# A change to a kernel

A Trainium2 kernel in Tile. Each change is traced through the code before it is run; then its result is given, and at the end why.

## The inputs

From the reference program:

~~~python
D_MODEL = 2048
BATCH = 1
SEQ = 512
DEPTH = 1
CHUNK = 64
PLE_DIM = 256
D_MIX = D_MODEL
RET_WIDTH = D_MIX // 2
DIFF_WIDTH = D_MIX - RET_WIDTH
RET_HEADS = 8
RET_DV = RET_WIDTH // RET_HEADS
RET_DK = RET_DV // 2
DIFF_HEADS = 8
DIFF_DV = DIFF_WIDTH // DIFF_HEADS
DIFF_DH = DIFF_DV // 2
Q_BLOCK = 128
ROPE_BASE = 10000.0
EPS = 1e-6
RET_Q_COLS = RET_HEADS * RET_DK
RET_K_COLS = RET_HEADS * RET_DK
RET_V_COLS = RET_WIDTH
RET_G_COLS = RET_WIDTH
DIFF_Q_COLS = DIFF_HEADS * 2 * DIFF_DH
DIFF_K_COLS = DIFF_HEADS * 2 * DIFF_DH
DIFF_V_COLS = DIFF_WIDTH
DIFF_G_COLS = DIFF_WIDTH
D_IN = RET_Q_COLS + RET_K_COLS + RET_V_COLS + RET_G_COLS + DIFF_Q_COLS + DIFF_K_COLS + DIFF_V_COLS + DIFF_G_COLS
kernel_name = 'hybrid_retention_diffattn_layer'
F32 = jnp.float32
_first_inputs = setup_inputs
_narrow_inputs = setup_inputs
~~~

The reference program's inputs, by name, type and shape:

~~~text
x: float32 [1, 512, 2048]
p: float32 [1, 1, 512, 256]
attn_norm: float32 [1, 2048]
w_in: float32 [1, 2048, 7168]
ret_gn: float32 [1, 1024]
diff_qn: float32 [1, 64]
diff_kn: float32 [1, 64]
diff_lq1: float32 [1, 64]
diff_lk1: float32 [1, 64]
diff_lq2: float32 [1, 64]
diff_lk2: float32 [1, 64]
diff_subln: float32 [1, 128]
w_out: float32 [1, 2048, 2048]
ple_norm: float32 [1, 2048]
w_ple_gate: float32 [1, 2048, 2048]
w_ple_proj: float32 [1, 256, 2048]
~~~

## The kernel

This version passes the check below.

~~~python
from collections import deque
from contextlib import ExitStack
import numpy as np
import concourse.bass as bass
import concourse.tile as tile
from concourse import mybir
from concourse.masks import make_identity
from concourse._compat import with_exitstack
F32 = mybir.dt.float32
F32R = mybir.dt.float32r
AF = mybir.ActivationFunctionType
ALU = mybir.AluOpType
AX = mybir.AxisListType
P = 128
S = 512
D = 2048
KB = D // P
EPS = 1e-6
CW = 256
OFF_RQ, OFF_RK, OFF_RV, OFF_RG = 0, 512, 1024, 2048
OFF_DQ, OFF_DK, OFF_DV, OFF_DG = 3072, 4096, 5120, 6144
NEG = -1.0e30
def f(ap):
    return ap.bitcast(F32)
@with_exitstack
def tile_layer(
    ctx: ExitStack,
    tc: tile.TileContext,
    xT: bass.AP,
    pT: bass.AP,
    w_in: bass.AP,
    w_out: bass.AP,
    w_gate: bass.AP,
    w_proj: bass.AP,
    cols: bass.AP,
    lams: bass.AP,
    cosT: bass.AP,
    sinT: bass.AP,
    decay: bass.AP,
    outT: bass.AP,
):
    nc = tc.nc
    PSUM = bass.MemoryType.PSUM
    const = ctx.enter_context(tc.tile_pool(name="const", bufs=1))
    upool = ctx.enter_context(tc.tile_pool(name="upool", bufs=1))
    wpool = ctx.enter_context(tc.tile_pool(name="wpool", bufs=4))
    onp = ctx.enter_context(tc.tile_pool(name="onp", bufs=1))
    tmp = ctx.enter_context(tc.tile_pool(name="tmp", bufs=2))
    small = ctx.enter_context(tc.tile_pool(name="small", bufs=4))
    ps = ctx.enter_context(tc.tile_pool(name="ps", bufs=1, space=PSUM))
    def bank(tag, bufs, name):
        return ps.tile([P, S], F32, tag=tag, name=name, bufs=bufs)
    nc.scalar.preload_act_table_set("natural_log_exp_and_others")
    ident = const.tile([P, P], F32, name="ident")
    make_identity(nc, ident)
    ones = const.tile([P, P], F32R, name="ones")
    nc.vector.memset(f(ones), 1.0)
    bd = const.tile([P, P], F32R, name="bd")
    nc.vector.memset(f(bd), 0.0)
    nc.vector.memset(f(bd)[0:64, 0:64], 1.0)
    nc.vector.memset(f(bd)[64:128, 64:128], 1.0)
    ct = const.tile([P, 43], F32, name="ct")
    nc.scalar.dma_start(ct, cols)
    g_attn, g_ple, g_ret = ct[:, 0:16], ct[:, 16:32], ct[:, 32:40]
    g_dk = ct[:, 41:42]
    lt = const.tile([P, 4, 64], F32, name="lt")
    nc.scalar.dma_start(lt, lams)
    g_dq = const.tile([P, 1], F32, name="g_dq")
    nc.vector.tensor_scalar(g_dq, ct[:, 40:41], 0.125, None, ALU.mult)
    g_sub = const.tile([P, 1], F32, name="g_sub")
    nc.vector.tensor_scalar(g_sub, ct[:, 42:43], 0.8, None, ALU.mult)
    lsum = const.tile([P, 2], F32, name="lsum")
    lpr = const.tile([P, 2, 64], F32, name="lpr")
    nc.vector.tensor_tensor(lpr[:, 0, :], lt[:, 0, :], lt[:, 1, :], ALU.mult)
    nc.vector.tensor_tensor(lpr[:, 1, :], lt[:, 2, :], lt[:, 3, :], ALU.mult)
    nc.vector.tensor_reduce(lsum, lpr, AX.X, ALU.add)
    lexp = const.tile([P, 2], F32, name="lexp")
    nc.scalar.activation(lexp, lsum, AF.Exp)
    lam = const.tile([P, 1], F32, name="lam")
    nc.vector.tensor_tensor(lam, lexp[:, 0:1], lexp[:, 1:2], ALU.subtract)
    nc.vector.tensor_scalar(lam, lam, 0.2, None, ALU.add)
    coef = const.tile([P, 2], F32, name="coef")
    labs = const.tile([P, 1], F32, name="labs")
    nc.vector.scalar_tensor_tensor(labs, lam, -1.0, lam, ALU.mult, ALU.max)
    nc.vector.tensor_scalar(labs, labs, 1.0, None, ALU.max)
    nc.vector.reciprocal(coef[:, 0:1], labs)
    nc.vector.scalar_tensor_tensor(coef[:, 1:2], lam, -1.0, coef[:, 0:1], ALU.mult, ALU.mult)
    eps_d = const.tile([P, 1], F32, name="eps_d")
    nc.vector.tensor_scalar(eps_d, coef[:, 0:1], coef[:, 0:1], EPS, ALU.mult, ALU.mult)
    nc.vector.tensor_scalar(eps_d, eps_d, 2.0**-62, None, ALU.max)
    thr = const.tile([P, 1], F32, name="thr")
    nc.vector.tensor_scalar(thr, coef[:, 0:1], 0.5, 2.0**64, ALU.min, ALU.mult)
    nc.vector.tensor_scalar(thr, thr, thr, None, ALU.mult)
    def split(hi, lo, src, gain=None):
        if gain is None:
            nc.scalar.activation(hi, src, AF.Copy)
            nc.vector.tensor_tensor(lo, src, f(hi), ALU.subtract)
        else:
            nc.scalar.activation(hi, src, AF.Copy, scale=gain)
            nc.vector.scalar_tensor_tensor(lo, src, gain, f(hi), ALU.mult, ALU.subtract)
    def mm3(out, ah, al, bh, bl, start, stop):
        nc.tensor.matmul(out, lhsT=ah, rhs=bh, start=start, stop=False, skip_group_check=True)
        nc.tensor.matmul(out, lhsT=ah, rhs=bl, start=False, stop=False, skip_group_check=True)
        nc.tensor.matmul(out, lhsT=al, rhs=bh, start=False, stop=stop, skip_group_check=True)
    def wchunk(wd, n0, nk, name, first=False):
        wv = wd.rearrange("(kb p) n -> p kb n", p=P)
        for k0 in range(0, nk, 4):
            kn = min(4, nk - k0)
            with tc.high_priority():
                raw = wpool.tile([P, 4, CW], F32, tag="wraw", name=f"wr_{name}_{k0}", bufs=2)
                step = 2 if first and k0 == 0 else kn
                for s in range(0, kn, step):
                    nc.sync.dma_start(raw[:, s:s + step, :], wv[:, k0 + s:k0 + s + step, n0:n0 + CW])
            for s in range(0, kn, 2):
                with tc.high_priority():
                    wh = wpool.tile([P, 2, CW], F32R, tag="whi", name=f"wh_{name}_{k0 + s}")
                    wl = wpool.tile([P, 2, CW], F32R, tag="wlo", name=f"wl_{name}_{k0 + s}")
                    split(wh, wl, raw[:, s:s + 2, :])
                yield k0 + s, wh, wl
    steps = deque()
    def run(job):
        for _ in job:
            if steps:
                step = steps.popleft()
                if step is not None:
                    step()
    def flush():
        while steps:
            step = steps.popleft()
            if step is not None:
                step()
    def proj_fm(wd, n0, nk, mh, ml, name, done, tag=("acc", 4), first=False):
        acc = [bank(*tag, f"acc_{name}_{j}") for j in range(2)]
        for k0, wh, wl in wchunk(wd, n0, nk, name, first):
            for s in range(2):
                k = k0 + s
                for j in range(2):
                    c = slice(j * P, (j + 1) * P)
                    mm3(acc[j], wh[:, s, c], wl[:, s, c], mh[k], ml[k], k == 0, k == nk - 1)
            if k0 + 2 < nk:
                yield
        done(acc)
        yield
    u_hi, u_lo = [], []
    rcol = const.tile([P, 4], F32, name="rcol")
    R1 = const.tile([P, S], F32, name="R1")
    def proj_v(n0, pool, name, done, first=False):
        acc = [bank("acc", 4, f"acc_{name}_{j}") for j in range(2)]
        for k0, wh, wl in wchunk(w_in, n0, KB, name, first):
            for s in range(2):
                k = k0 + s
                for t in range(4):
                    c = slice(t * P, (t + 1) * P)
                    o = acc[t // 2][:, (t % 2) * CW:(t % 2 + 1) * CW]
                    mm3(o, u_hi[k][:, c], u_lo[k][:, c], wh[:, s, :], wl[:, s, :],
                        k == 0 and t % 2 == 0, k == KB - 1)
            if k0 + 2 < KB:
                yield
        vh = pool.tile([P, 4, CW], F32R, tag="vh", name=f"vh_{name}")
        vl = pool.tile([P, 4, CW], F32R, tag="vl", name=f"vl_{name}")
        for t in range(4):
            o = acc[t // 2][:, (t % 2) * CW:(t % 2 + 1) * CW]
            split(vh[:, t, :], vl[:, t, :], o, rcol[:, t:t + 1])
        done(vh, vl)
        yield
    def rsqrt(y, z, ss, scale):
        nc.scalar.activation(y, ss, AF.Ln, scale=scale)
        nc.scalar.activation(y, y, AF.Exp, scale=-0.5)
        nc.scalar.activation(z, y, AF.Square)
        nc.vector.scalar_tensor_tensor(z, ss, -0.5 * scale, z, ALU.mult, ALU.mult)
    with ExitStack() as st:
        xp = st.enter_context(tc.tile_pool(name="xp", bufs=1))
        ssum = xp.tile([P, S], F32, name="ssum")
        for k in range(KB):
            xt = xp.tile([P, S], F32, tag=f"xt{k}", name=f"xt{k}")
            nc.scalar.dma_start(xt, xT[k * P:(k + 1) * P, :])
            uh = upool.tile([P, S], F32R, tag=f"uh{k}", name=f"uh{k}")
            ul = upool.tile([P, S], F32R, tag=f"ul{k}", name=f"ul{k}")
            split(uh, ul, xt, g_attn[:, k:k + 1])
            u_hi.append(uh)
            u_lo.append(ul)
            sq = ssum if k == 0 else tmp.tile([P, S], F32, tag="sq", name=f"xsq{k}")
            nc.scalar.activation(sq, xt, AF.Square)
            if k:
                nc.vector.tensor_tensor(ssum, ssum, sq, ALU.add)
        sh = tmp.tile([P, S], F32R, tag="hi", name="s1h", bufs=1)
        sl = tmp.tile([P, S], F32R, tag="lo", name="s1l", bufs=1)
        split(sh, sl, ssum)
    def row_norm():
        def rms_inv(out, src, a, y, z):
            nc.vector.tensor_scalar(a, src, 1.0 / D, EPS, ALU.mult, ALU.add)
            rsqrt(y, z, a, 1.0)
            nc.vector.scalar_tensor_tensor(out, z, 1.5, y, ALU.add, ALU.mult)
        pc = bank("tp", 1, "rc_ps")
        for t in range(4):
            c = slice(t * P, (t + 1) * P)
            nc.tensor.matmul(pc[:, 2 * t:2 * t + 2], lhsT=sh[:, c], rhs=ones[:, 0:2],
                             start=True, stop=False, skip_group_check=True)
            nc.tensor.matmul(pc[:, 2 * t:2 * t + 2], lhsT=sl[:, c], rhs=ones[:, 0:2],
                             start=False, stop=True, skip_group_check=True)
        pr = bank("o", 1, "r1_ps")
        nc.tensor.matmul(pr, lhsT=ones, rhs=sh, start=True, stop=False)
        nc.tensor.matmul(pr, lhsT=ones, rhs=sl, start=False, stop=True)
        rms_inv(rcol, pc[:, 0:8].rearrange("p (t two) -> p t two", two=2)[:, :, 0],
                *(small.tile([P, 4], F32, tag="sts", name=f"rc{i}") for i in range(3)))
        rms_inv(R1, pr, tmp.tile([P, S], F32, tag="t0", name="r1a"),
                tmp.tile([P, S], F32, tag="y", name="r1y", bufs=1),
                tmp.tile([P, S], F32, tag="sq", name="r1z"))
    def squares(src, eps, name, pool=tmp, bufs=1):
        sq = pool.tile([P, S], F32, tag="sq", name=f"sq_{name}", bufs=2)
        nc.scalar.activation(sq, src, AF.Square)
        sh = pool.tile([P, S], F32R, tag="hi", name=f"sqh_{name}", bufs=bufs)
        sl = pool.tile([P, S], F32R, tag="lo", name=f"sql_{name}", bufs=bufs)
        nc.vector.tensor_scalar(sh, sq, eps, None, ALU.add)
        nc.vector.scalar_tensor_tensor(sl, sq, eps, f(sh), ALU.add, ALU.subtract)
        return sq, sh, sl
    def normed(t, sq, sel, width, tag, name, cut=None):
        z, sh, sl = sq
        ss = bank(tag, 1, f"ss_{name}")
        nc.tensor.matmul(ss, lhsT=sel, rhs=sh, start=True, stop=False)
        nc.tensor.matmul(ss, lhsT=sel, rhs=sl, start=False, stop=True)
        y = tmp.tile([P, S], F32, tag="y", name=f"y_{name}", bufs=1)
        rsqrt(y, z, ss, 1.0 / width)
        if cut is not None:
            nc.vector.scalar_tensor_tensor(y, ss, cut, y, ALU.is_lt, ALU.mult)
        nc.vector.tensor_tensor(t, t, y, ALU.mult)
        nc.vector.scalar_tensor_tensor(t, z, 1.5, t, ALU.add, ALU.mult)
    on_d = [onp.tile([P, S], F32, tag=f"ond{h}", name=f"ond{h}") for h in range(8)]
    A0, A1 = slice(0, 64), slice(64, 128)
    with ExitStack() as st:
        dp = st.enter_context(tc.tile_pool(name="dp", bufs=2))
        def stack_q(t, h):
            qa = dp.tile([P, S], F32R, tag="qa", name=f"qa{h}")
            qb = dp.tile([P, S], F32R, tag="qb", name=f"qb{h}")
            nc.scalar.activation(qa[A0], t[A0], AF.Copy, scale=g_dq[A0])
            nc.scalar.activation(qb[A1], t[A1], AF.Copy, scale=g_dq[A1])
            nc.vector.scalar_tensor_tensor(qa[A1], t[A0], g_dq[A0], f(qa)[A0], ALU.mult, ALU.subtract)
            nc.vector.scalar_tensor_tensor(qb[A0], t[A1], g_dq[A1], f(qb)[A1], ALU.mult, ALU.subtract)
            return qa, qb
        def stack_k(t, h):
            k0 = dp.tile([P, S], F32R, tag="k0", name=f"k0{h}")
            k1 = dp.tile([P, S], F32R, tag="k1", name=f"k1{h}")
            kl = dp.tile([P, S], F32R, tag="kl", name=f"kl{h}")
            nc.scalar.activation(k0[A0], t[A0], AF.Copy, scale=g_dk[A0])
            nc.scalar.activation(k1[A1], t[A1], AF.Copy, scale=g_dk[A1])
            nc.vector.tensor_copy(k0[A1], f(k0)[A0])
            nc.vector.tensor_copy(k1[A0], f(k1)[A1])
            nc.vector.scalar_tensor_tensor(kl[A0], t[A0], g_dk[A0], f(k0)[A0], ALU.mult, ALU.subtract)
            nc.vector.scalar_tensor_tensor(kl[A1], t[A1], g_dk[A1], f(k1)[A1], ALU.mult, ALU.subtract)
            return k0, k1, kl
        def diff_steps(h, pair):
            own = {}
            j = h % 2
            def scores(b):
                qa, qb = pair["q", j]
                k0, k1, kl = pair["k", j]
                L = (b + 1) * P
                c = slice(b * P, (b + 1) * P)
                sts = small.tile([P, 4], F32, tag="sts", name=f"sts{h}_{b}")
                pt = [dp.tile([P, S], F32, tag=f"p{i}", name=f"p{i}_{h}_{b}") for i in range(2)]
                for i, (qs, ks, half) in enumerate(((qa, k0, A0), (qb, k1, A1))):
                    sc = bank("sc", 2, f"sc{h}_{b}_{i}")
                    nc.tensor.matmul(sc[:, :L], lhsT=qs[:, c], rhs=ks[:, :L], start=True, stop=False)
                    nc.tensor.matmul(sc[:, :L], lhsT=qs[half, c], rhs=kl[half, :L], start=False, stop=True)
                    nc.vector.memset(sc[A0, L - 64:L], NEG)
                    nc.vector.tensor_reduce(sts[:, i:i + 1], sc[:, :L], AX.X, ALU.max, negate=True)
                    nc.scalar.activation(pt[i][:, :L], sc[:, :L], AF.Exp, bias=sts[:, i:i + 1],
                                         accum_out=sts[:, 2 + i:3 + i])
                rs = small.tile([P, 2], F32, tag="rs", name=f"rs{h}_{b}")
                nc.vector.reciprocal(rs, sts[:, 2:4])
                nc.vector.tensor_tensor(rs, rs, coef, ALU.mult)
                nc.scalar.activation(pt[0][:, :L], pt[0][:, :L], AF.Copy, scale=rs[:, 0:1])
                nc.vector.scalar_tensor_tensor(pt[0][:, :L], pt[1][:, :L], rs[:, 1:2], pt[0][:, :L],
                                               ALU.mult, ALU.add)
                own[b] = pt[0]
            def turn(b):
                if b == 0:
                    own["ath"] = dp.tile([P, 13 * P], F32R, tag="ath", name=f"ath{h}")
                    own["atl"] = dp.tile([P, 13 * P], F32R, tag="atl", name=f"atl{h}")
                L = (b + 1) * P
                tr = bank("tp", 1, f"tr{h}_{b}")
                for kb in range(b + 1):
                    nc.tensor.transpose(tr[:, kb * P:(kb + 1) * P], own[b][:, kb * P:(kb + 1) * P], ident)
                trv = tr[:, :L].rearrange("p (k q) -> p k q", q=P)
                hv, lv = (own[n].rearrange("p (x q) -> p x q", q=P)[:, b:b + 3 * b + 1:3, :]
                          for n in ("ath", "atl"))
                split(hv, lv, trv)
            def values():
                vh, vl = pair["v"]
                o = bank("o", 1, f"od{h}")
                hc = slice(j * P, (j + 1) * P)
                for kb in range(4):
                    c = slice((kb * 3 + kb) * P, (kb * 3 + 4) * P)
                    mm3(o[:, kb * P:], vh[:, kb, hc], vl[:, kb, hc], own["ath"][:, c], own["atl"][:, c],
                        kb == 0, kb == 3)
                nc.scalar.activation(on_d[h], o, AF.Copy)
                own["sq"] = squares(on_d[h], eps_d, f"d{h}", dp, 2)
            def norm():
                normed(on_d[h], own["sq"], ones, P, ("tp", "o")[j], f"d{h}", cut=thr)
            return scores, turn, values, norm
        def pair_jobs(hp):
            pair = {}
            def v_done(vh, vl):
                pair["v"] = vh, vl
            def qk_done(which, stack):
                def done(acc):
                    pre = []
                    for j in range(2):
                        t = tmp.tile([P, S], F32, tag="t0", name=f"t0_{which}{hp}_{j}")
                        nc.vector.tensor_tensor(t, acc[j], R1, ALU.mult)
                        pre.append(t)
                    sqs = [squares(pre[0], EPS, f"{which}{hp}_0")]
                    def step(j):
                        if j:
                            sqs.append(squares(pre[1], EPS, f"{which}{hp}_1"))
                        normed(pre[j], sqs[j], bd, 64, ("tp", "o")[j], f"{which}{hp}_{j}")
                        pair[which, j] = stack(pre[j], 2 * hp + j)
                    steps.extend([None, lambda: step(0), lambda: step(1)])
                    if which == "k":
                        queue_heads()
                return done
            def queue_heads():
                (sa, ta, va, na), (sb, tb, vb, nb) = (diff_steps(2 * hp + j, pair) for j in range(2))
                def both(*fs):
                    return lambda: [g(*x) for g, *x in fs]
                steps.extend([None, None, lambda: sa(0), lambda: sb(0)])
                for b in range(1, 4):
                    steps.extend([both((ta, b - 1), (sa, b)), both((tb, b - 1), (sb, b))])
                steps.extend([lambda: ta(3), lambda: tb(3), va, vb, na, nb])
            return (lambda first: proj_v(OFF_DV + hp * CW, dp, f"dv{hp}", v_done, first),
                    lambda first: proj_fm(w_in, OFF_DQ + hp * CW, KB, u_hi, u_lo, f"dq{hp}",
                                          qk_done("q", stack_q), ("sc", 2) if first else ("acc", 4), first),
                    lambda first: proj_fm(w_in, OFF_DK + hp * CW, KB, u_hi, u_lo, f"dk{hp}",
                                          qk_done("k", stack_k)))
        for hp in range(4):
            jv, jq, jk = pair_jobs(hp)
            if hp == 0:
                a, b = jv(True), jq(True)
                for i in range(KB // 2):
                    if i == KB // 2 - 1:
                        row_norm()
                    next(a)
                    next(b)
                run(jk(False))
            else:
                run(jq(False))
                run(jk(False))
                run(jv(False))
        ahead = []
        for off, name in ((OFF_RQ, "rq0"), (OFF_RK, "rk0")):
            run(proj_fm(w_in, off, KB, u_hi, u_lo, name, ahead.append))
        flush()
    onr_pool = ctx.enter_context(tc.tile_pool(name="onr", bufs=1))
    on_r = [onr_pool.tile([P, S], F32, tag=f"onr{h}", name=f"onr{h}") for h in range(8)]
    with ExitStack() as st:
        rp = st.enter_context(tc.tile_pool(name="rp", bufs=2))
        rc = st.enter_context(tc.tile_pool(name="rc", bufs=1))
        cr = rc.tile([P, S], F32, name="cr")
        sr = rc.tile([P, S], F32, name="sr")
        nc.sync.dma_start(cr, cosT)
        nc.sync.dma_start(sr, sinT)
        nc.vector.tensor_tensor(cr, cr, R1, ALU.mult)
        nc.vector.tensor_tensor(sr, sr, R1, ALU.mult)
        def rope(acc, name):
            zs = tmp.tile([P, S], F32, tag="sq", name=f"zs_{name}")
            t = tmp.tile([P, S], F32, tag="t0", name=f"rt_{name}")
            for a in range(4):
                b = a ^ 1
                nc.scalar.activation(zs[32 * a:32 * a + 32], acc[32 * b:32 * b + 32], AF.Copy)
            nc.vector.tensor_tensor(t, acc, cr, ALU.mult)
            nc.vector.tensor_tensor(zs, zs, sr, ALU.mult)
            nc.vector.tensor_tensor(t, t, zs, ALU.add)
            return t
        def ret_steps(h, qkv):
            own = {}
            (qd, ql, half), ks = qkv["q", h], qkv["k", h]
            vh, vl = qkv["v"]
            hc = slice((h % 2) * P, (h % 2 + 1) * P)
            def scores(k0):
                if k0 == 0:
                    own["dec"] = rp.tile([P, S], F32, tag="dec", name=f"dec{h}")
                    nc.sync.dma_start(own["dec"], decay[h])
                for kb in (k0, k0 + 1):
                    N = S - kb * P
                    c = slice(kb * P, (kb + 1) * P)
                    sc = bank("sc", 2, f"rs{h}_{kb}")
                    nc.tensor.matmul(sc[:, :N], lhsT=ks[:, c], rhs=qd[:, kb * P:], start=True, stop=False)
                    nc.tensor.matmul(sc[:, :N], lhsT=ks[half, c], rhs=ql[half, kb * P:], start=False, stop=True)
                    sf = rp.tile([P, S], F32, tag="sf", name=f"sf{h}_{kb}")
                    sh = rp.tile([P, S], F32R, tag="sh", name=f"sh{h}_{kb}")
                    sl = rp.tile([P, S], F32R, tag="sl", name=f"sl{h}_{kb}")
                    nc.vector.tensor_tensor(sf[:, :N], sc[:, :N], own["dec"][:, :N], ALU.mult)
                    split(sh[:, :N], sl[:, :N], sf[:, :N])
                    own[kb] = sh, sl
            def values(k0):
                if k0 == 0:
                    own["o"] = bank("o", 1, f"or{h}")
                o = own["o"]
                for kb in (k0, k0 + 1):
                    N = S - kb * P
                    sh, sl = own[kb]
                    mm3(o[:, kb * P:], vh[:, kb, hc], vl[:, kb, hc], sh[:, :N], sl[:, :N], kb == 0, kb == 3)
                if k0:
                    nc.scalar.activation(on_r[h], o, AF.Copy)
                    own["sq"] = squares(on_r[h], EPS, f"r{h}")
            def norm():
                normed(on_r[h], own["sq"], ones, P, "tp", f"r{h}")
            return scores, values, norm
        pending = []
        def queue_ret(h, qkv):
            s, v, n = ret_steps(h, qkv)
            last = pending.pop() if pending else None
            def first():
                if last:
                    last[0](2)
                s(0)
            def second():
                if last:
                    last[1]()
            def third():
                v(0)
                s(2)
            steps.extend([first, second, third, None])
            pending.append((v, n))
        for g in range(2):
            qkv = {}
            def q_done(acc, g=g, qkv=qkv):
                for j in range(2):
                    t = rope(acc[j], f"q{g}_{j}")
                    ql = rc.tile([P, S], F32R, tag=f"ql{j}", name=f"ql{g}_{j}")
                    for i, (half, oth) in enumerate(((A0, A1), (A1, A0))):
                        qd = rc.tile([P, S], F32R, tag=f"qd{j}{i}", name=f"qd{g}_{j}{i}")
                        nc.scalar.activation(qd[half], t[half], AF.Copy)
                        nc.vector.tensor_copy(qd[oth], f(qd)[half])
                        nc.vector.tensor_tensor(ql[half], t[half], f(qd)[half], ALU.subtract)
                        qkv["q", 4 * g + 2 * j + i] = qd, ql, half
            def k_done(acc, g=g, qkv=qkv):
                for j in range(2):
                    t = rope(acc[j], f"k{g}_{j}")
                    for i, (half, oth) in enumerate(((A0, A1), (A1, A0))):
                        ks = rc.tile([P, S], F32R, tag=f"ks{j}{i}", name=f"ks{g}_{j}{i}")
                        nc.scalar.activation(ks[half], t[half], AF.Copy)
                        nc.vector.tensor_tensor(ks[oth], t[half], f(ks)[half], ALU.subtract)
                        qkv["k", 4 * g + 2 * j + i] = ks
            if g == 0:
                q_done(ahead[0])
                k_done(ahead[1])
            else:
                run(proj_fm(w_in, OFF_RQ + g * CW, KB, u_hi, u_lo, f"rq{g}", q_done))
                run(proj_fm(w_in, OFF_RK + g * CW, KB, u_hi, u_lo, f"rk{g}", k_done))
            for hp in range(2 * g, 2 * g + 2):
                def v_done(vh, vl, hp=hp, qkv=qkv):
                    mine = {**qkv, "v": (vh, vl)}
                    steps.append(None)
                    queue_ret(2 * hp, mine)
                    queue_ret(2 * hp + 1, mine)
                run(proj_v(OFF_RV + hp * CW, rp, f"rv{hp}", v_done))
        v, n = pending.pop()
        steps.extend([lambda: v(2), None, n])
        ahead = []
        for i in range(2):
            run(proj_fm(w_in, OFF_DG + i * CW, KB, u_hi, u_lo, f"g8_{i}", ahead.append))
        flush()
    mixp = ctx.enter_context(tc.tile_pool(name="mixp", bufs=1))
    m_hi, m_lo = [None] * KB, [None] * KB
    def gates(off, on, gain, base, ahead=()):
        def gate(n, ag):
            for j in range(2):
                h = 2 * n + j
                g = tmp.tile([P, S], F32, tag="t0", name=f"g{base}_{h}")
                nc.vector.tensor_tensor(g, ag[j], R1, ALU.mult)
                nc.scalar.activation(g, g, AF.Silu)
                nc.vector.scalar_tensor_tensor(g, on[h], gain(h), g, ALU.mult, ALU.mult)
                b = base + h
                m_hi[b] = mixp.tile([P, S], F32R, tag=f"mh{b}", name=f"mh{b}")
                m_lo[b] = mixp.tile([P, S], F32R, tag=f"ml{b}", name=f"ml{b}")
                split(m_hi[b], m_lo[b], g)
        for n in range(4):
            if n < len(ahead):
                gate(n, ahead[n])
            else:
                run(proj_fm(w_in, off + n * CW, KB, u_hi, u_lo, f"g{base}_{n}",
                            lambda acc, n=n: gate(n, acc)))
    gates(OFF_DG, on_d, lambda h: g_sub, 8, ahead)
    gates(OFF_RG, on_r, lambda h: g_ret[:, h:h + 1], 0)
    h_hi, h_lo, h_sb = [], [], []
    ssum = small.tile([P, S], F32, name="ssum2", bufs=1)
    def residual(n, ao):
        for j in range(2):
            b = 2 * n + j
            pool, tag = (onp, f"ond{b}") if b < 8 else (onr_pool, f"onr{b - 8}")
            ht = pool.tile([P, S], F32, tag=tag, name=f"h{b}")
            nc.scalar.dma_start(ht, xT[b * P:(b + 1) * P, :])
            nc.vector.tensor_tensor(ht, ao[j], ht, ALU.add)
            hh = upool.tile([P, S], F32R, tag=f"uh{b}", name=f"hh{b}")
            hl = upool.tile([P, S], F32R, tag=f"ul{b}", name=f"hl{b}")
            split(hh, hl, ht, g_ple[:, b:b + 1])
            sq = ssum if b == 0 else tmp.tile([P, S], F32, tag="sq", name=f"hsq{b}")
            nc.scalar.activation(sq, ht, AF.Square)
            if b:
                nc.vector.tensor_tensor(ssum, ssum, sq, ALU.add)
            h_hi.append(hh)
            h_lo.append(hl)
            h_sb.append(ht)
    for n in range(8):
        run(proj_fm(w_out, n * CW, KB, m_hi, m_lo, f"o{n}", lambda acc, n=n: residual(n, acc)))
    p_hi, p_lo = [], []
    for k in range(2):
        pt = tmp.tile([P, S], F32, tag="t0", name=f"pt{k}")
        nc.scalar.dma_start(pt, pT[k * P:(k + 1) * P, :])
        ph = mixp.tile([P, S], F32R, tag=f"mh{8 + k}", name=f"ph{k}")
        pl = mixp.tile([P, S], F32R, tag=f"ml{8 + k}", name=f"pl{k}")
        split(ph, pl, pt)
        p_hi.append(ph)
        p_lo.append(pl)
    sh = tmp.tile([P, S], F32R, tag="hi", name="s2h", bufs=1)
    sl = tmp.tile([P, S], F32R, tag="lo", name="s2l", bufs=1)
    split(sh, sl, ssum)
    pr = bank("tp", 1, "r2_ps")
    nc.tensor.matmul(pr, lhsT=ones, rhs=sh, start=True, stop=False)
    nc.tensor.matmul(pr, lhsT=ones, rhs=sl, start=False, stop=True)
    a2 = tmp.tile([P, S], F32, tag="t0", name="a2")
    nc.vector.tensor_scalar(a2, pr, 1.0 / D, EPS, ALU.mult, ALU.add)
    y2 = tmp.tile([P, S], F32, tag="y", name="y2", bufs=1)
    z2 = tmp.tile([P, S], F32, tag="sq", name="z2")
    nc.scalar.preload_act_table_set("natural_log_exp_and_others")
    rsqrt(y2, z2, a2, 1.0)
    nc.vector.scalar_tensor_tensor(R1, z2, 1.5, y2, ALU.add, ALU.mult)
    def output(n, ag):
        pp = [bank("sc", 2, f"pp{n}_{j}") for j in range(2)]
        for k0, wh, wl in wchunk(w_proj, n * CW, 2, f"pp{n}"):
            for k in range(2):
                for j in range(2):
                    c = slice(j * P, (j + 1) * P)
                    mm3(pp[j], wh[:, k, c], wl[:, k, c], p_hi[k], p_lo[k], k == 0, k == 1)
        for j in range(2):
            b = 2 * n + j
            g = tmp.tile([P, S], F32, tag="t0", name=f"fg{b}")
            nc.vector.tensor_tensor(g, ag[j], R1, ALU.mult)
            nc.scalar.activation(g, g, AF.Sigmoid)
            nc.vector.tensor_tensor(g, pp[j], g, ALU.mult)
            nc.vector.tensor_tensor(h_sb[b], h_sb[b], g, ALU.add)
            nc.sync.dma_start(outT[b * P:(b + 1) * P, :], h_sb[b])
    for n in range(8):
        run(proj_fm(w_gate, n * CW, KB, h_hi, h_lo, f"pg{n}", lambda acc, n=n: output(n, acc)))
def _tables():
    pos = np.arange(S, dtype=np.float32)
    inv = np.float32(10000.0) ** (-np.arange(32, dtype=np.float32) / np.float32(32))
    ang = (pos[:, None] * inv[None, :].astype(np.float32)).astype(np.float32)
    cos, sin = np.cos(ang).T, np.sin(ang).T
    cosT = np.concatenate([cos, cos, cos, cos], 0).astype(np.float32)
    sinT = np.concatenate([-sin, sin, -sin, sin], 0).astype(np.float32)
    j = np.arange(P)[:, None]
    i = np.arange(S)[None, :]
    lg = np.log1p(-np.exp2(-5.0 - np.arange(8)))
    dec = np.exp(np.abs(i - j)[None] * lg[:, None, None]) * 64.0 ** -0.5
    dec = np.where((j // 64 <= i // 64)[None], dec, 0.0).astype(np.float32)
    return np.ascontiguousarray(cosT), np.ascontiguousarray(sinT), np.ascontiguousarray(dec)
def kernel(**inputs):
    import concourse.bacc as _bacc
    from concourse.bass_utils import run_bass_kernel_spmd as _run
    a = {n: np.asarray(v) for n, v in inputs.items()}
    def blocks(v):
        return v.reshape(-1, P).T
    def twice(v):
        return np.concatenate([v, v]).reshape(P, 1)
    cols = np.concatenate(
        [blocks(a["attn_norm"][0]), blocks(a["ple_norm"][0]), blocks(a["ret_gn"][0]),
         twice(a["diff_qn"][0]), twice(a["diff_kn"][0]), a["diff_subln"][0].reshape(P, 1)], 1)
    lams = np.stack([a["diff_lq1"][0], a["diff_lk1"][0], a["diff_lq2"][0], a["diff_lk2"][0]])
    lams = np.broadcast_to(lams[None], (P, 4, 64))
    cosT, sinT, dec = _tables()
    arrays = {
        "xT": a["x"][0].T, "pT": a["p"][0, 0].T, "w_in": a["w_in"][0], "w_out": a["w_out"][0],
        "w_gate": a["w_ple_gate"][0], "w_proj": a["w_ple_proj"][0],
        "cols": cols, "lams": lams, "cosT": cosT, "sinT": sinT, "decay": dec,
    }
    arrays = {n: np.ascontiguousarray(v) for n, v in arrays.items()}
    nc = _bacc.Bacc("TRN2", target_bir_lowering=False, num_devices=1)
    args = [
        nc.dram_tensor(n, v.shape, mybir.dt.from_np(v.dtype), kind="ExternalInput").ap()
        for n, v in arrays.items()
    ]
    args.append(nc.dram_tensor("outT", (D, S), F32, kind="ExternalOutput").ap())
    with tile.TileContext(nc) as tc:
        tile_layer(tc, *args)
    r = _run(nc, [arrays], core_ids=[0])
    return np.ascontiguousarray(r.results[0]["outT"].T).reshape(1, S, D)
~~~

## The check

Each version is built for the chip and then run in the instruction-level simulator with its race detector on. The run must end, and the outputs must be finite and agree with the reference within bounds. A version can fail by a data race, a semaphore race, a deadlock, NaN or inf, wrong values, a read of memory that it has not written, or a refusal by the build. The simulator fills memory that was never written with NaN and refuses most reads of bytes that still belong to an earlier tile. Tile gives a tile its slot at its first write; tiles of one tag take their slots in the order in which the code first writes them, while other ready work may be reordered; a deadlock over slots is found when the kernel is built. The race detector takes semaphore waits and drains, with what follows from them, as order. Queue order serves between TensorE's matmuls and transposes, except in the row-tile case below; on another engine it does not order a compute instruction's write after an earlier compute instruction's read, whatever the distance. It also counts as data races, when nothing orders them, two engines on one PSUM bank and 32-partition quadrant, reads included; two matmuls from different row tiles of one tiling mode into one bank and quadrant; and two Pool instructions in which different Q7 cores both read or both write the same 16 partitions, the cores being counted from each operand's start partition. A wait on an engine's compute instruction covers its earlier compute instructions. Most reads of SBUF or PSUM bytes last written under another tensor's name are refused, padding included.

## Change 1, to the kernel above

~~~diff
--- before.py
+++ after.py
@@ -60,11 +60,11 @@
     nc.vector.memset(f(bd)[0:64, 0:64], 1.0)
     nc.vector.memset(f(bd)[64:128, 64:128], 1.0)
     ct = const.tile([P, 43], F32, name="ct")
-    nc.scalar.dma_start(ct, cols)
+    nc.sync.dma_start(ct, cols)
     g_attn, g_ple, g_ret = ct[:, 0:16], ct[:, 16:32], ct[:, 32:40]
     g_dk = ct[:, 41:42]
     lt = const.tile([P, 4, 64], F32, name="lt")
-    nc.scalar.dma_start(lt, lams)
+    nc.gpsimd.dma_start(lt, lams)
     g_dq = const.tile([P, 1], F32, name="g_dq")
     nc.vector.tensor_scalar(g_dq, ct[:, 40:41], 0.125, None, ALU.mult)
     g_sub = const.tile([P, 1], F32, name="g_sub")
@@ -144,8 +144,8 @@
     u_hi, u_lo = [], []
     rcol = const.tile([P, 4], F32, name="rcol")
     R1 = const.tile([P, S], F32, name="R1")
-    def proj_v(n0, pool, name, done, first=False):
-        acc = [bank("acc", 4, f"acc_{name}_{j}") for j in range(2)]
+    def proj_v(n0, name, done, tag=("acc", 4), first=False):
+        acc = [bank(*tag, f"acc_{name}_{j}") for j in range(2)]
         for k0, wh, wl in wchunk(w_in, n0, KB, name, first):
             for s in range(2):
                 k = k0 + s
@@ -156,41 +156,28 @@
                         k == 0 and t % 2 == 0, k == KB - 1)
             if k0 + 2 < KB:
                 yield
+        done(acc)
+        yield
+    def split_v(acc, pool, name):
         vh = pool.tile([P, 4, CW], F32R, tag="vh", name=f"vh_{name}")
         vl = pool.tile([P, 4, CW], F32R, tag="vl", name=f"vl_{name}")
         for t in range(4):
             o = acc[t // 2][:, (t % 2) * CW:(t % 2 + 1) * CW]
             split(vh[:, t, :], vl[:, t, :], o, rcol[:, t:t + 1])
-        done(vh, vl)
-        yield
+        return vh, vl
     def rsqrt(y, z, ss, scale):
         nc.scalar.activation(y, ss, AF.Ln, scale=scale)
         nc.scalar.activation(y, y, AF.Exp, scale=-0.5)
         nc.scalar.activation(z, y, AF.Square)
         nc.vector.scalar_tensor_tensor(z, ss, -0.5 * scale, z, ALU.mult, ALU.mult)
-    with ExitStack() as st:
-        xp = st.enter_context(tc.tile_pool(name="xp", bufs=1))
-        ssum = xp.tile([P, S], F32, name="ssum")
-        for k in range(KB):
-            xt = xp.tile([P, S], F32, tag=f"xt{k}", name=f"xt{k}")
-            nc.scalar.dma_start(xt, xT[k * P:(k + 1) * P, :])
-            uh = upool.tile([P, S], F32R, tag=f"uh{k}", name=f"uh{k}")
-            ul = upool.tile([P, S], F32R, tag=f"ul{k}", name=f"ul{k}")
-            split(uh, ul, xt, g_attn[:, k:k + 1])
-            u_hi.append(uh)
-            u_lo.append(ul)
-            sq = ssum if k == 0 else tmp.tile([P, S], F32, tag="sq", name=f"xsq{k}")
-            nc.scalar.activation(sq, xt, AF.Square)
-            if k:
-                nc.vector.tensor_tensor(ssum, ssum, sq, ALU.add)
-        sh = tmp.tile([P, S], F32R, tag="hi", name="s1h", bufs=1)
-        sl = tmp.tile([P, S], F32R, tag="lo", name="s1l", bufs=1)
-        split(sh, sl, ssum)
-    def row_norm():
+    def row_norm(ssum):
         def rms_inv(out, src, a, y, z):
             nc.vector.tensor_scalar(a, src, 1.0 / D, EPS, ALU.mult, ALU.add)
             rsqrt(y, z, a, 1.0)
             nc.vector.scalar_tensor_tensor(out, z, 1.5, y, ALU.add, ALU.mult)
+        sh = tmp.tile([P, S], F32R, tag="hi", name="s1h", bufs=1)
+        sl = tmp.tile([P, S], F32R, tag="lo", name="s1l", bufs=1)
+        split(sh, sl, ssum)
         pc = bank("tp", 1, "rc_ps")
         for t in range(4):
             c = slice(t * P, (t + 1) * P)
@@ -225,6 +212,32 @@
             nc.vector.scalar_tensor_tensor(y, ss, cut, y, ALU.is_lt, ALU.mult)
         nc.vector.tensor_tensor(t, t, y, ALU.mult)
         nc.vector.scalar_tensor_tensor(t, z, 1.5, t, ALU.add, ALU.mult)
+    with ExitStack() as st:
+        xp = st.enter_context(tc.tile_pool(name="xp", bufs=1))
+        ssum = xp.tile([P, S], F32, name="ssum")
+        def load_x(k):
+            with tc.high_priority():
+                xt = xp.tile([P, S], F32, tag=f"xt{k}", name=f"xt{k}")
+                nc.sync.dma_start(xt, xT[k * P:(k + 1) * P, :])
+                uh = upool.tile([P, S], F32R, tag=f"uh{k}", name=f"uh{k}")
+                ul = upool.tile([P, S], F32R, tag=f"ul{k}", name=f"ul{k}")
+                split(uh, ul, xt, g_attn[:, k:k + 1])
+            u_hi.append(uh)
+            u_lo.append(ul)
+            sq = ssum if k == 0 else tmp.tile([P, S], F32, tag="sq", name=f"xsq{k}")
+            nc.scalar.activation(sq, xt, AF.Square)
+            if k:
+                nc.vector.tensor_tensor(ssum, ssum, sq, ALU.add)
+        start = []
+        a = proj_v(OFF_DV, "dv0", start.append, first=True)
+        b = proj_fm(w_in, OFF_DQ, KB, u_hi, u_lo, "dq0", start.append, ("sc", 2), True)
+        for i in range(KB // 2):
+            load_x(2 * i)
+            load_x(2 * i + 1)
+            if i == KB // 2 - 1:
+                row_norm(ssum)
+            next(a)
+            next(b)
     on_d = [onp.tile([P, S], F32, tag=f"ond{h}", name=f"ond{h}") for h in range(8)]
     A0, A1 = slice(0, 64), slice(64, 128)
     with ExitStack() as st:
@@ -258,13 +271,20 @@
                 c = slice(b * P, (b + 1) * P)
                 sts = small.tile([P, 4], F32, tag="sts", name=f"sts{h}_{b}")
                 pt = [dp.tile([P, S], F32, tag=f"p{i}", name=f"p{i}_{h}_{b}") for i in range(2)]
+                if b < 2:
+                    sc = bank("sc", 2, f"sc{h}_{b}")
+                    sc = [sc[:, i * 256:i * 256 + L] for i in range(2)]
+                else:
+                    sc = [bank("sc", 2, f"sc{h}_{b}_{i}")[:, :L] for i in range(2)]
                 for i, (qs, ks, half) in enumerate(((qa, k0, A0), (qb, k1, A1))):
-                    sc = bank("sc", 2, f"sc{h}_{b}_{i}")
-                    nc.tensor.matmul(sc[:, :L], lhsT=qs[:, c], rhs=ks[:, :L], start=True, stop=False)
-                    nc.tensor.matmul(sc[:, :L], lhsT=qs[half, c], rhs=kl[half, :L], start=False, stop=True)
-                    nc.vector.memset(sc[A0, L - 64:L], NEG)
-                    nc.vector.tensor_reduce(sts[:, i:i + 1], sc[:, :L], AX.X, ALU.max, negate=True)
-                    nc.scalar.activation(pt[i][:, :L], sc[:, :L], AF.Exp, bias=sts[:, i:i + 1],
+                    nc.tensor.matmul(sc[i], lhsT=qs[:, c], rhs=ks[:, :L], start=True, stop=False,
+                                     skip_group_check=True)
+                    nc.tensor.matmul(sc[i], lhsT=qs[half, c], rhs=kl[half, :L], start=False, stop=True,
+                                     skip_group_check=True)
+                for i in range(2):
+                    nc.vector.memset(sc[i][A0, L - 64:L], NEG)
+                    nc.vector.tensor_reduce(sts[:, i:i + 1], sc[i], AX.X, ALU.max, negate=True)
+                    nc.scalar.activation(pt[i][:, :L], sc[i], AF.Exp, bias=sts[:, i:i + 1],
                                          accum_out=sts[:, 2 + i:3 + i])
                 rs = small.tile([P, 2], F32, tag="rs", name=f"rs{h}_{b}")
                 nc.vector.reciprocal(rs, sts[:, 2:4])
@@ -300,8 +320,8 @@
             return scores, turn, values, norm
         def pair_jobs(hp):
             pair = {}
-            def v_done(vh, vl):
-                pair["v"] = vh, vl
+            def v_done(acc):
+                pair["v"] = split_v(acc, dp, f"dv{hp}")
             def qk_done(which, stack):
                 def done(acc):
                     pre = []
@@ -315,7 +335,7 @@
                             sqs.append(squares(pre[1], EPS, f"{which}{hp}_1"))
                         normed(pre[j], sqs[j], bd, 64, ("tp", "o")[j], f"{which}{hp}_{j}")
                         pair[which, j] = stack(pre[j], 2 * hp + j)
-                    steps.extend([None, lambda: step(0), lambda: step(1)])
+                    steps.extend([None, None, lambda: step(0), lambda: step(1)])
                     if which == "k":
                         queue_heads()
                 return done
@@ -327,28 +347,21 @@
                 for b in range(1, 4):
                     steps.extend([both((ta, b - 1), (sa, b)), both((tb, b - 1), (sb, b))])
                 steps.extend([lambda: ta(3), lambda: tb(3), va, vb, na, nb])
-            return (lambda first: proj_v(OFF_DV + hp * CW, dp, f"dv{hp}", v_done, first),
-                    lambda first: proj_fm(w_in, OFF_DQ + hp * CW, KB, u_hi, u_lo, f"dq{hp}",
-                                          qk_done("q", stack_q), ("sc", 2) if first else ("acc", 4), first),
-                    lambda first: proj_fm(w_in, OFF_DK + hp * CW, KB, u_hi, u_lo, f"dk{hp}",
-                                          qk_done("k", stack_k)))
+            return v_done, qk_done("q", stack_q), qk_done("k", stack_k)
         for hp in range(4):
-            jv, jq, jk = pair_jobs(hp)
+            v_done, q_done, k_done = pair_jobs(hp)
             if hp == 0:
-                a, b = jv(True), jq(True)
-                for i in range(KB // 2):
-                    if i == KB // 2 - 1:
-                        row_norm()
-                    next(a)
-                    next(b)
-                run(jk(False))
+                v_done(start[0])
+                q_done(start[1])
             else:
-                run(jq(False))
-                run(jk(False))
-                run(jv(False))
+                run(proj_fm(w_in, OFF_DQ + hp * CW, KB, u_hi, u_lo, f"dq{hp}", q_done))
+            run(proj_fm(w_in, OFF_DK + hp * CW, KB, u_hi, u_lo, f"dk{hp}", k_done))
+            if hp:
+                run(proj_v(OFF_DV + hp * CW, f"dv{hp}", v_done))
         ahead = []
         for off, name in ((OFF_RQ, "rq0"), (OFF_RK, "rk0")):
             run(proj_fm(w_in, off, KB, u_hi, u_lo, name, ahead.append))
+        run(proj_v(OFF_RV, "rv0", ahead.append, ("sc", 2)))
         flush()
     onr_pool = ctx.enter_context(tc.tile_pool(name="onr", bufs=1))
     on_r = [onr_pool.tile([P, S], F32, tag=f"onr{h}", name=f"onr{h}") for h in range(8)]
@@ -449,12 +462,15 @@
                 run(proj_fm(w_in, OFF_RQ + g * CW, KB, u_hi, u_lo, f"rq{g}", q_done))
                 run(proj_fm(w_in, OFF_RK + g * CW, KB, u_hi, u_lo, f"rk{g}", k_done))
             for hp in range(2 * g, 2 * g + 2):
-                def v_done(vh, vl, hp=hp, qkv=qkv):
-                    mine = {**qkv, "v": (vh, vl)}
+                def v_done(acc, hp=hp, qkv=qkv):
+                    mine = {**qkv, "v": split_v(acc, rp, f"rv{hp}")}
                     steps.append(None)
                     queue_ret(2 * hp, mine)
                     queue_ret(2 * hp + 1, mine)
-                run(proj_v(OFF_RV + hp * CW, rp, f"rv{hp}", v_done))
+                if hp == 0:
+                    v_done(ahead[2])
+                else:
+                    run(proj_v(OFF_RV + hp * CW, f"rv{hp}", v_done))
         v, n = pending.pop()
         steps.extend([lambda: v(2), None, n])
         ahead = []
~~~

### Trace

1. Hunks in order.
- `ct` loads from the sync queue, `lt` from gpsimd; both are plain fp32 copies.
- `proj_v` takes a PSUM tag and hands `acc` to `done`; the split moves into `split_v` (tags vh, vl).
- The x load block moves down; the split of `ssum` moves into `row_norm(ssum)` (tags hi, lo).
- New start block: `load_x` is interleaved with dv0 (tag acc) and dq0 (tag sc), with `xp` open.
- `scores`: for b<2 both halves share one sc bank at columns 0 and 256; all matmuls are written before the softmax.
- `v_done` calls `split_v`; `qk_done` queues one more `None`.
- The job loop is rewritten; rv0 is projected early into `("sc", 2)` before `flush()`.
- Retention hp 0 uses `ahead[2]`.

2. PSUM tags: acc 4, sc 2, tp 1, o 1, which is 8 banks. No tag is added.

3. Start block. On trip i, `load_x(2i)` and `load_x(2i+1)` precede `next(a)`, which reads `u_hi[k0+s]` with k0=2i. The lists hold those entries by then. On trip 7, `row_norm` writes `rcol` and `R1`, and the eighth `next` runs `done(acc)`, so `start` = [dv0, dq0]. `split_v` and `q_done` come later in program order and read written `rcol` and `R1`. dq0's two sc tiles are read in `q_done` at once and released.

4. Shared sc bank for b<2. The order is i=0 start, i=0 accumulate, i=1 start, i=1 accumulate. The Trainium skill's page "PSUM — Partial Sum Buffer" states that a first matmul clears the written bits of the bank and not the data. Group 0 is finished before group 1 starts, so its values survive. For b=1, L=256 gives columns 0:256 and 256:512, inside the 512 of the bank. The K=64 matmuls from partitions 0:64 and 64:128 now target one bank, with only a full K=128 matmul between them. The same page warns that different row tiles may not write one bank at once and that software must order them. Nothing in the code puts a wait between them, so a bank conflict is open at run time. It matters only if the build succeeds.

5. Step queue counts. Each `run` pops one step per yield: 7 yields inside the loop plus one after `done`, so 8, with `done` executed before the eighth pop. A q job pushes 4 steps (None, None, step0, step1). A k job pushes 4 plus the heads: 4 + 6 + 6 = 16, so 20 in total. The head list H1..H16 is: None, None, sa0, sb0, (ta0,sa1), (tb0,sb1), (ta1,sa2), (tb1,sb2), (ta2,sa3), (tb2,sb3), ta3, tb3, va, vb, na, nb.
- hp0: `q_done` gives 4. dk0 pops these 4 in its first 7 yields; done pushes 20, one pop leaves 19.
- hp1 dq1: 7 pops leave 12, +4 is 16, one pop leaves 15. dk1: 8, +20, one pop leaves 27. dv1: 8 pops leave 19.
- hp2 and hp3 start from 19 and end at 19 in the same way.

So after dv3 the queue holds 19 of k3's 20 entries: None, step0, step1, H1..H16.

6. The `pair` dictionary. After dv(hp), the k steps and heads run during the next jobs, and `pair["v"]` is already set. For hp1, the q1 steps sit behind 11 older entries after dq1's last pop. dk1 pops 8 and leaves 3 old entries (vb, na, nb) plus the 4 q steps, and dv1 consumes these 7 plus one None. Head 0's va ran in dk1 and vb runs on dv1's first pop, both before `v_done` of dv1 asks for new vh and vl slots (bufs 2). The Python keys exist when they are read.

7. Tail of the diff section.
- rq0 pops 8: None, step0, step1, H1, H2, H3 (sa0), H4 (sb0), H5 (ta0, sa1).
- rk0 pops 8: H6..H13, which includes the last scores, `(tb2,sb3)` at H10, then ta3, tb3, va.
- rv0 starts with only vb, na, nb left.

Question: does any `scores` step need an sc bank after rv0 takes both? rv0's acc tiles are first written in its first chunk. The remaining steps use `bank("o", 1, ...)` for vb, and tp and o for na and nb. All sc tiles of the diff scores are written earlier and released by their Exp. The sc suspicion closes in this section.

8. The o tag: va writes od6 and copies it out; vb writes od7 and copies it out; nb takes o after that. The squares use `dp` with bufs 2 for hi and lo, so va and vb each hold one until na and nb. No cycle forms here.

9. Held banks entering retention: acc×4 (rq0, rk0) and sc×2 (rv0). `q_done(ahead[0])` and `k_done(ahead[1])` release acc; `v_done(ahead[2])` splits rv0 and releases sc before any `rs` tile. Their destinations are in rc and rp, opened after `dp` closes. Closing `dp` needs vb, na and nb, none of which needs acc or sc.

10. Retention queue. `v_done` for hp0 pushes 9 entries: None, 4 for head 0, 4 for head 1. rv1 pops 7 (None, f0, s0, t0, None, f1, s1), done pushes 9, and one pop takes t1. That leaves 10: None, None, and heads 2 and 3. rq1 pops 7 (None, None, f2, s2, t2, None, f3); then `q_done` for g=1 runs.

Question: is a bufs=1 `qd`/`ql` tile still read after its tag is rewritten? `rc` has bufs=1. Head 3 uses `qd0_11` and `ql0_1`. Its `third` step calls `s(2)`, which reads `qd[:, kb*P:]` and `ql[half, ...]`. t3 has not been popped: the queue still holds s3, t3, None when `q_done(g=1)` writes tags `ql1` and `qd11`. In the passing version rv0 ran here too and the count was the same: rv0 pushed 9 and popped 1 to leave 8; rv1 popped 7 to leave 1, pushed 9 and popped 1 to leave 9. rq1's 7 pops then started from one None: None, f2, s2, t2, None, f3, s3. So t3 also came after `q_done` there, and the late read alone does not show a fault.

11. What is new is s3 after `q_done`. s3 is `last[1]()`, the norm of head 2. Its squares were written in f3 through `squares(on_r[2], EPS, ...)`: an `sq` tile with tag sq, bufs 2, held until `normed` reads z. `q_done` ropes write `zs_q1_0` and `zs_q1_1` on tag sq, so one slot remains for them. `zs_q1_0` is released after rope 0's last add, which needs only t0 and acc. `zs_q1_1` follows it the same way. The t0 tiles `rt_q1_0` and `rt_q1_1` take both t0 slots. `rt_q1_1` is released only when `qd1_11` and `ql1_1` are written, which waits for t3's `s(2)`. t3's `v(0)` needs bank o, free after f3. `s(2)` needs sf, sh and sl slots, and sh (bufs 2) is freed by `v(0)`. `normed` uses tp and y and no t0. Rk1's `k_done` comes after t3. The chain resolves without a cycle.

12. Forecast. No slot cycle and no unwritten read turned up, and the new DMA queues are legal. The open fault is from step 4: `qs[A0]`/`kl[A0]` and `qs[A1]`/`kl[A1]` are 64-row tiles of one mode writing one bank on all four quadrants. Both are written before any reader, so no semaphore separates them. In the passing code each i had its own tile. The check counts this as a race, first at `sc0_0`, unless the full matmul between them serves as order. A data race is expected.

Verdict before the run: it fails with a data race (chance of passing: 35 in 100).

### Result

The version failed with a data race.

~~~text
PsumBankConflict: PSUM bank conflict (core 0): PE WRITE(sc0_0_1043) and the earlier PE WRITE(sc0_0_1043) both use PSUM bank 4, partitions 0-31, and nothing orders them: the earlier instruction is PE instruction #476 and engine PE is only synchronized with PE instructions through #438. PSUM collision: two Tensor Engine matmuls from different row tiles (stationary operands at SBUF partitions 0 and 64, tiling mode 64x128) write the same PSUM bank quadrant (partitions 0-127 and 0-127) without ordering. The PE array runs different row tiles of one tiling mode concurrently; on trn2 this is NRT error 1004 (PSUM_COLLISION) at 4 or more fp32 columns per matmul and silently wrong sums at 1-2 columns.
Prior Instruction I-1045 :  PE Matmult wait:S[DVE_49]>=119 out=[dt.float32@sc0_0_1043_set:[[512, 128], [1, 128]]] in=[dt.float32r@kl0_940_set:[[512, 64], [1, 128]], dt.float32r@qa0_770_set:[[512, 64], [1, 128]]] start_tensor_calc=False stop_tensor_calc=True tile_size=(64, 128) tile_position=(0, 0)  update:S[PE_49]++1
Current Instruction I-1047 :  PE Matmult wait:S[DVE_49]>=121 out=[dt.float32@sc0_0_1043_set+256:[[512, 128], [1, 128]]] in=[dt.float32r@kl0_940_set+32768:[[512, 64], [1, 128]], dt.float32r@qb0_771_set+32768:[[512, 64], [1, 128]]] start_tensor_calc=False stop_tensor_calc=True tile_size=(64, 128) tile_position=(64, 0)  update:S[PE_49]++1
~~~

## Trying a fix

Step 4 found this fault: I-1045 (`qa0`, `kl0`, row 0) and I-1047 (`qb0`, row 64) write `sc0_0` at columns 0 and 256, bank 4, unordered. The `b < 2` sharing set it off, for b=1 too; each half needs its own bank.

~~~diff
--- before.py
+++ after.py
@@ -272,9 +272,5 @@
                 sts = small.tile([P, 4], F32, tag="sts", name=f"sts{h}_{b}")
                 pt = [dp.tile([P, S], F32, tag=f"p{i}", name=f"p{i}_{h}_{b}") for i in range(2)]
-                if b < 2:
-                    sc = bank("sc", 2, f"sc{h}_{b}")
-                    sc = [sc[:, i * 256:i * 256 + L] for i in range(2)]
-                else:
-                    sc = [bank("sc", 2, f"sc{h}_{b}_{i}")[:, :L] for i in range(2)]
+                sc = [bank("sc", 2, f"sc{h}_{b}_{i}")[:, :L] for i in range(2)]
                 for i, (qs, ks, half) in enumerate(((qa, k0, A0), (qb, k1, A1))):
                     nc.tensor.matmul(sc[i], lhsT=qs[:, c], rhs=ks[:, :L], start=True, stop=False,
~~~

The two 64-row matmuls of a step now write different banks, and a later step takes a bank only after its readers release it. PSUM stays at 8 banks. Each early step now holds both `sc` slots, as b=2 and b=3 already do, and its softmax needs no third, so no slot cycle is expected. The remaining risk is a fault in the retention hand-over, which the stopped run may not have reached. Chance of passing: 88 in 100.

The patched version passed the check.

The run confirms that a bank per half removes the conflict and that the retention hand-over passes; no chip run of the patched version is shown. The patch cures the fault and gives up the shared bank for b<2. "each half needs its own bank" is too strong: a wait between the two writes would also do. `skip_group_check=True` in `scores`, added by the change, could now go.

## Why change 1 failed

The Trainium skill's page "PSUM — Partial Sum Buffer" states that different row tiles may not access one bank at once and that software must order them; the full matmul written between them supplies no wait. In the passing kernel a tile per half protected the same matmuls.

A chip may be exposed too: that page reports error 1004 at 4 or more fp32 columns, and these write 128; no chip run of the case with a full matmul between is shown.

The trace in hindsight. The forecast was right. Step 4 found the shared bank, and step 12 named `sc0_0`. The result settles its doubt: the full matmul between does not count as order.

Step 6 recounts correctly. After dq1's last pop the 11 older entries are H6..H16, so dk1 pops H6..H13 and leaves 3; dv1 then pops 3+4+1=8, leaving 19.

Steps 5 and 7 recount correctly. The pop counts of step 10 are right, but its sentence that in the passing version rv0 "ran here too and the count was the same" is false: after the change rv0 runs before `flush()`, and rq1 starts with 10 entries against 9 in the passing version, which is why s3 falls after `q_done`. The verdict does not rest on that sentence.

Steps 7 to 11 found no slot cycle. The failing version got past the build, where such a cycle would show, and the patched version ran to the end and passed.

To carry over. When a change packs two matmul outputs into one PSUM tile, compare the start partitions and row counts of their `lhsT` operands. Matmuls from different row tiles of one tiling mode, such as 64-row ones starting at partitions 0 and 64, need separate PSUM tiles, a wait or an explicit drain where their outputs would share a bank and a 32-partition quadrant, even with disjoint columns and a full matmul between them.
